# A change to a kernel

A Trainium2 kernel in raw Bass. Each change is traced through the code before it is run; then its result is given, and at the end why.

## The inputs

From the reference program:

~~~python
D_MODEL = 2048
BATCH = 1
SEQ = 512
DEPTH = 1
GRID_W = 64
CTX_LEN = 256
N_MIXERS = 4
NORM_EPS = 1e-6
D_FF = 4 * D_MODEL
N_ADA = 6
FNO_GROUPS = 4
GMLP_CHUNK = 128
GMLP_HEADS = 16
GMLP_WIDTH = D_MODEL
DIFF_HEADS = 8
DIFF_HEAD_DIM = D_MODEL // DIFF_HEADS // 2
DIFF_BLOCK_Q = 128
ROPE_THETA = 10000.0
GLA_HEADS = 4
GLA_DK = D_MODEL // 2
GLA_DV = D_MODEL
GLA_DK_HEAD = GLA_DK // GLA_HEADS
GLA_DV_HEAD = GLA_DV // GLA_HEADS
GLA_GATE_RANK = 16
GLA_TAU = 16.0
GLA_CHUNK = 64
GLA_IN = 2 * GLA_DK + 2 * GLA_DV + 2 * GLA_GATE_RANK
kernel_name = 'hybrid_interleaved_fourier_gmlp_diffattn_gla_dit'
_drawn_inputs = setup_inputs
def setup_inputs(seed: int = 0) -> dict:
    key = jax.random.key(seed)
    keys = iter(jax.random.split(key, 32))
    f32 = jnp.float32
    d = D_MODEL
    def nrm(shape, scale):
        return jax.random.normal(next(keys), shape, f32) * scale
    def gain(shape):
        return 1.0 + 0.05 * jax.random.normal(next(keys), shape, f32)
    n_a, n_b, n_c, n_d = (_layer_count(m) for m in range(N_MIXERS))
    return {
        'x': nrm((BATCH, SEQ, d), 1.0),
        'c': nrm((BATCH, d), 1.0),
        'ctx': nrm((BATCH, CTX_LEN, d), 1.0),
        'c_ctx': nrm((d,), 1.0),
        'w_ada': nrm((DEPTH, d, N_ADA * d), 0.5 * d ** -0.5),
        'b_ada': nrm((DEPTH, N_ADA * d), 0.02),
        'g_norm_mix': gain((DEPTH, d)),
        'g_norm_ffn': gain((DEPTH, d)),
        'w_ffn_in': nrm((DEPTH, d, D_FF), d ** -0.5),
        'w_ffn_out': nrm((DEPTH, D_FF, d), D_FF ** -0.5),
        'g_final': gain((d,)),
        'fno_w_out': nrm((n_a, d, d), d ** -0.5),
        'gmlp_w_in': nrm((n_b, d, 2 * GMLP_WIDTH), d ** -0.5),
        'gmlp_ln_g': gain((n_b, GMLP_WIDTH)),
        'gmlp_ln_b': nrm((n_b, GMLP_WIDTH), 0.02),
        'gmlp_w_s': nrm((n_b, GMLP_HEADS, GMLP_CHUNK, GMLP_CHUNK), GMLP_CHUNK ** -0.5),
        'gmlp_b_s': gain((n_b, GMLP_HEADS, GMLP_CHUNK)),
        'gmlp_w_out': nrm((n_b, GMLP_WIDTH, d), GMLP_WIDTH ** -0.5),
        'diff_w_in': nrm((n_c, d, 3 * d), d ** -0.5),
        'diff_lambda': nrm((n_c, 4, DIFF_HEAD_DIM), 0.1),
        'diff_subln_g': gain((n_c, 2 * DIFF_HEAD_DIM)),
        'diff_w_out': nrm((n_c, d, d), d ** -0.5),
        'gla_w_in': nrm((n_d, d, GLA_IN), d ** -0.5),
        'gla_w_gate_up': nrm((n_d, 2, GLA_GATE_RANK, GLA_DK), GLA_GATE_RANK ** -0.5),
        'gla_b_gate': nrm((n_d, 2, GLA_DK), 0.1),
        'gla_norm_g': gain((n_d, GLA_DV_HEAD)),
        'gla_w_out': nrm((n_d, GLA_DV, d), GLA_DV ** -0.5),
    }
def setup_inputs(seed=0):
    import zlib
    import numpy as np
    out = dict(_drawn_inputs(seed))
    spreads = {}
    factors = {'g_norm_mix': 4.867, 'g_norm_ffn': 3.326}
    for name, (base, spread) in spreads.items():
        noise = np.random.default_rng([zlib.crc32(name.encode()), seed]).standard_normal(out[name].shape)
        drawn = base * np.exp(spread * noise) if base else spread * noise
        out[name] = jnp.asarray(drawn.astype(out[name].dtype))
    for name, factor in factors.items():
        out[name] = (out[name] * factor).astype(out[name].dtype)
    return out
~~~

## The kernel

This version passes the check below. Parts that the changes do not touch are left out, as marked.

~~~python
import math
from contextlib import ExitStack
import numpy as np
import concourse.bass as bass
from concourse import mybir
def fourier_ffn_block(nc, x, c, w_ada, vectors, bias_rows, g_final, w_mix, w_ffn_in, w_ffn_out,
                      seq_table, cos_table, sin_table, identity, out):
    F32, F32R = mybir.dt.float32, mybir.dt.float32r
    ALU, ACT = mybir.AluOpType, mybir.ActivationFunctionType
    P = 128
    N, D = x.shape
    FF = w_ffn_in.shape[1]
    TT = N // P
    DT = D // P
    GROUPS = 4
    GD = D // GROUPS
    GT = GD // P
    FT = 3
    HALF = N // 2
    COLS = 512
    UK = 4
    UNIT = UK * COLS
    DB = D // COLS
    CH = 1024
    CHUNKS = FF // CH
    HT = CH // P
    RAW = 4
    WS = 2
# ... lines 29 to 47 stand in the diff
                  ("down", 2, 0), ("down", 2, 1), ("down", 3, 0), ("down", 3, 1)]
    chunk_units = up_units + down_units
    UP_END = [1 + max(j for j, w in enumerate(chunk_units) if w[:2] == ("up", g)) for g in range(HB)]
    DOWN_END = [1 + max(j for j, w in enumerate(chunk_units) if w[:2] == ("down", d)) for d in range(DB)]
    LAST_SCALE = DT - SHARE
    MODS1 = 5
    MODS_READY = MODS1 + 3
    per_up = DT // len(up_units)
    for i, w in enumerate(up_units):
        units += [w] * (i > 0) + [("ada", GATE2, k) for k in range(per_up * i, per_up * (i + 1))]
    units += down_units
    LATER = len(units)
    CU = len(chunk_units)
    assert CU % RAW == 0 and CU % WS == 0 and len(mix_units) % WS == 0
    MU = len(mix_units)
    GATE1_AT = 6
# ... lines 64 to 69 stand in the diff
    weight_order = [w for w in units if w[0] in ("mix", "up", "down")]
    position = {("c0",) + w if w[0] in ("up", "down") else w: u for u, w in enumerate(units)}
    def unit_at(chunk, j):
        if isinstance(chunk, int) and chunk == 0:
            return position[("c0",) + chunk_units[j]]
        return (chunk - 1) * CU + (LATER + j)
    def slot_of(chunk, j):
        return unit_at(0, j) % RAW if isinstance(chunk, int) and chunk == 0 else (LATER + j) % RAW
# ... lines 78 to 90 left out
    with ExitStack() as ctx:
# ... lines 92 to 97 left out
        def place(name, shape, dt, at, skip=0):
            return nc.alloc_sbuf_tensor_at(name, shape, dt, offset=at + 4 * skip)
        at_x, at_acts, at_hid, at_w = (region(TT * D), region(2 * DT * N), region(2 * HT * N),
                                       region(2 * WS * UNIT))
        at_raw, at_gate, at_acc, at_tmp = region(RAW * UNIT), region(D), region(D), region(D)
        xres = place("xres", [P, TT, D], F32, at_x)
        acts = place("acts", [P, DT, 2, N], F32R, at_acts)
        fo = place("fo", [P, DT, 2, N], F32R, at_acts)
        spec = place("spec", [P, DT, N], F32, at_acts, skip=DT * N)
        hid = place("hid", [P, HT, 2, N], F32R, at_hid)
        seqt = place("seqt", [P, 2, TT, N], F32R, at_hid)
# ... lines 109 to 114 stand in the diff
        sint = place("sint", [P, 2, GT, 2 * P], F32R, at_gate)
        raw = place("raw", [P, RAW, UNIT], F32, at_raw)
        gate = place("gate", [P, D], F32, at_gate)
        acc_a = place("acc_a", [P, D], F32, at_acc)
        acc_s = place("acc_s", [P, D], F32, at_gate)
        gfin = place("gfin", [P, D], F32, at_acc)
        gained = place("gained", [P, TT, D], F32, at_acts)
        junk = place("junk", [P, D], F32, at_tmp)
# ... lines 123 to 127 left out
        rows = place("rows", [P, COLS], F32, at_tmp, skip=2 * N + 2 * HALF)
        hmod = place("hmod", [P, 2, N], F32, at_tmp)
        def small(name, shape):
            words = int(np.prod(shape[1:]))
            return place(name, shape, F32, region(words))
        ident = small("ident", [P, P])
        ones = small("ones", [P, P])
        vecs = small("vecs", [P, P])
        vec_t = small("vec_t", [P, P])
        c_rows = small("c_rows", [DT, P])
        c_exp = small("c_exp", [P, DT])
        c_den = small("c_den", [P, DT])
        c_t = small("c_t", [P, DT])
        silu = small("silu", [P, DT])
        at_silu32 = region(DT * 32)
# ... lines 143 to 148 stand in the diff
        ssq = small("ssq", [P, 3, TT])
# ... lines 150 to 161 stand in the diff
        turned = sem("turned")
        vec_ready = sem("vec_ready")
        exp_done = sem("exp_done")
        silu_step = sem("silu_step")
# ... lines 166 to 173 left out
        gemv_step = sem("gemv_step")
        col_sum = sem("col_sum")
        gemv_pe = sem("gemv_pe")
        rows_out, rows_turned = sem("rows_out"), sem("rows_turned")
        scale_sum = sem("scale_sum")
        shift_ready, shift_sum = sem("shift_ready"), sem("shift_sum")
        block0_out = sem("block0_out")
        zero_step = sem("zero_step")
# ... lines 182 to 184 left out
        mod_step = sem("mod_step")
        modp_hi, modp_lo = sem("modp_hi"), sem("modp_lo")
        chan_sum = sem("chan_sum")
# ... lines 188 to 192 left out
        y_read = sem("y_read")
        x_updated = sem("x_updated")
# ... lines 195 to 208 left out
        def _(sp):
# ... lines 210 to 242 left out
            for u, w in enumerate(units):
                if u >= RAW:
                    sp.wait_ge(*consumed(units[u - RAW]))
                load(w, u % RAW)
            with sp.Fori(1, CHUNKS) as chunk:
                for j, w in enumerate(chunk_units):
                    sp.wait_ge(w_lo, chunk * CU + (MU + j - RAW + 1))
                    load(w, slot_of(chunk, j), chunk)
            for t in range(TT):
                sp.wait_ge(y_scaled, t + 1)
                sp.wait_ge(y_normed, t + 1)
                sp.dma_start(out[t * P:(t + 1) * P, :], xres[:, t, :]).then_inc(stored, 16)
# ... lines 255 to 264 stand in the diff
            for d in range(DB - 1):
                cols = slice(COLS * d, COLS * (d + 1))
                pool.wait_ge(x_updated, Y1 + DB * (CHUNKS - 1) + d + 1)
                nc.gpsimd.tensor_tensor(gained[:, :, cols], xres[:, :, cols],
                                        gfin[:, cols].unsqueeze(1).to_broadcast([P, TT, COLS]),
                                        ALU.mult).then_inc(gain_done, 1)
            cols = slice(COLS * (DB - 1), D)
            for t in range(TT):
                if t < TT - 1:
                    pool.wait_ge(tile_updated, TT + t)
                else:
                    pool.wait_ge(x_updated, Y1 + DB * CHUNKS)
# ... lines 277 to 279 left out
        def _(act):
# ... lines 281 to 294 left out
            def table_high(dst, w):
                u = position[w]
                act.wait_ge(raw_full[u % RAW], filled[u])
                words = dst.shape[1] * dst.shape[2]
                nc.scalar.activation(dst, raw[:, u % RAW, 0:words].rearrange("p (a n) -> p a n", a=dst.shape[1]),
                                     ACT.Copy).then_inc(table_hi, 1)
            def evacuate_spec(d):
                act.wait_ge(spec_sum, d + 1)
                nc.scalar.activation(spec[:, d, :], banks[:, d % 4, :], ACT.Copy).then_inc(spec_done, 1)
                if d == LAST_SCALE:
                    rows_of(0)
            def rows_of(i):
# ... lines 307 to 319 stand in the diff
                if g >= 2:
                    act.wait_ge(chan_sum, 2 * (g - 1))
                for d in range(GT * g, GT * (g + 1)):
                    nc.scalar.activation(modp[:, (g + 1) % 2, 0, d % GT, :], spec[:, d, :], ACT.Copy,
                                         scale=mods[:, SCALE1, d:d + 1]).then_inc(modp_hi, 1)
            for q in range(GROUPS):
# ... lines 326 to 343 left out
            def weight_high(slot, full, ws, used):
# ... lines 345 to 347 left out
                nc.scalar.activation(wsp[:, ws, 0, :, :], raw[:, slot, :].rearrange("p (a n) -> p a n", a=UK),
                                     ACT.Copy).then_inc(w_hi, 1)
            def mix_high(n):
                u = position[("mix",) + mix_units[n]]
                weight_high(u % RAW, filled[u], (n + 1) % WS, n - WS + 1 if n >= WS else None)
            for g in range(GROUPS):
                for h in range(2):
# ... lines 355 to 360 stand in the diff
                        act.wait_ge(odd_zero, 1)
                    if s >= 2:
                        act.wait_ge(four_done, FT * (g - 1) + (1 if h == 0 else FT))
                    nc.scalar.activation(odd[:, h, 1:HALF], banks[:, 2 * h + 1, 1:HALF], ACT.Copy)\
                        .then_inc(odd_done, 1)
                    for r in range(0, 1) if h == 0 else range(1, FT):
                        i = FT * g + r
                        act.wait_ge(four_done, i + 1)
                        nc.scalar.activation(fo[:, GT * g + (0, 1, 3)[r], 0, :], four[:, i % 2, :], ACT.Copy)\
                            .then_inc(four_hi, 1)
                act.wait_ge(four_lo, FT * g + 1)
                first, mirror = fo[:, GT * g, :, :], fo[:, GT * g + 2, :, :]
                nc.scalar.activation(mirror[:, :, 1:N], first[:, :, N - 1:0:-1].bitcast(F32), ACT.Copy)\
                    .then_inc(mirrored, 1)
                nc.scalar.activation(mirror[:, :, 0:1], first[:, :, 0:1].bitcast(F32), ACT.Copy)\
# ... lines 376 to 382 stand in the diff
                for t in tiles:
                    if d == DB - 1 and t < TT - 1:
                        act.wait_ge(tile_updated, (TT - 1) * (stage - 1) + t + 1)
                    elif d == DB - 1:
                        act.wait_ge(x_updated, y)
                    if stage_squares[0] > TT:
                        act.wait_ge(sq_done, stage_squares[0])
                    nc.scalar.activation(block_junk[:, :], xres[:, t, COLS * d:COLS * (d + 1)], ACT.Square,
                                         accum_out=ssq_part[:, t, d:d + 1]).then_inc(sq_done, 1)
                    stage_squares[0] += 1
            stage_squares = [TT]
            rows_of(2)
            for n in range(1, MU):
                mix_high(n)
                if n == 5:
                    act.wait_ge(w_used, DT // UK)
                    nc.scalar.activation(gated[:, :, :], banks[:, 0:4, :], ACT.Copy).then_inc(block0_out, 1)
                if n == GATE1_AT + 1:
                    act.wait_ge(col_sum, 1)
                    nc.scalar.activation(gate[:, :].rearrange("p (a n) -> p a n", a=DB),
                                         banks[:, 0:4, :], ACT.Copy).then_inc(gate_ready, 1)
                for d in range(DB - 1):
                    if n == UPDATED[d] + 1:
# ... lines 406 to 415 stand in the diff
                    chunk_high(0, k // UK + 1)
                act.wait_ge(h2_turned, k + 1)
                if k >= 2:
                    act.wait_ge(h2_lo, k - 1)
                nc.scalar.activation(hmod[:, k % 2, :], banks[:, 4 + k % 4, :], ACT.Identity,
                                     scale=mods[:, SCALE2, k:k + 1],
                                     bias=mods[:, SHIFT2, k:k + 1]).then_inc(hmod_done, 1)
                act.wait_ge(hmod_done, k + 1)
                nc.scalar.activation(acts[:, k, 0, :], hmod[:, k % 2, :], ACT.Copy).then_inc(h2_hi, 1)
            def hidden_relu(chunk, g, half):
                h = HALVES * chunk + 2 * g + half
                act.wait_ge(w_used, CU * chunk + (MU + UP_END[g]))
                if half == 0 and g == 0:
                    act.wait_ge(x_updated, Y1 + DB * chunk)
# ... lines 430 to 434 left out
                nc.scalar.activation(relu[:, :, :], banks[:, b:b + 2, :], ACT.Relu).then_inc(h_relu, 1)
            def hidden_high(chunk, g, half):
# ... lines 437 to 439 left out
                nc.scalar.activation(hid[:, t:t + 2, 0, :], square[:, :, :], ACT.Copy).then_inc(h_hi, 1)
            def chunk_body(chunk):
                for j in range(CU):
                    if not (isinstance(chunk, int) and chunk == 0 and j < DT // UK):
                        if j == DT // UK + 1 or j == 2 * (DT // UK) + 1:
                            if j == 2 * (DT // UK) + 1 and isinstance(chunk, int) and chunk == 0:
                                act.wait_ge(col_sum, 4)
                                nc.scalar.activation(gate[:, :].rearrange("p (a n) -> p a n", a=DB),
                                                     banks[:, 0:4, :], ACT.Copy).then_inc(gate_ready, 1)
# ... lines 449 to 460 left out
            def scale_tile(t):
                act.wait_ge(inv_done, 3 + t)
                act.wait_ge(gain_done, DB + t)
# ... lines 464 to 471 left out
        def _(dve):
            nc.vector.memset(ones[:, :], 1.0).then_inc(ones_set, 1)
            dve.wait_ge(turned, 1)
            nc.vector.tensor_copy(c_t[:, :], banks[:, 1, 0:DT]).then_inc(vec_ready, 1)
            nc.vector.tensor_copy(vec_t[:, :], banks[:, 0, 0:P]).then_inc(vec_ready, 1)
            dve.wait_ge(exp_done, 1)
            nc.vector.tensor_scalar(c_den[:, :], c_exp[:, :], 1.0, None, ALU.add).then_inc(silu_step, 1)
            dve.wait_ge(silu_step, 1)
            nc.vector.reciprocal(c_exp[:, :], c_den[:, :]).then_inc(silu_step, 1)
# ... lines 481 to 486 stand in the diff
                dve.wait_ge(sq_done, TT + DB * TT * stage)
                if stage >= 1:
                    nc.vector.tensor_reduce(ssq[:, stage, :], ssq_part[:, :, :], mybir.AxisListType.X, ALU.add)\
                        .then_inc(ssq_sum, 1)
                    dve.wait_ge(ssq_sum, stage)
                nc.vector.tensor_scalar(mean[:, stage, :], ssq[:, stage, :], 1.0 / D, EPS,
                                        ALU.mult, ALU.add).then_inc(mean_done, 1)
# ... lines 494 to 496 left out
            steps = [0]
            def gemv(j, k):
                u = position[("ada", j, k)]
                s = u % RAW
                acc = {SCALE1: acc_s, SHIFT2: acc_b}.get(j, acc_a)
                if k == 0:
                    if j == SHIFT2:
# ... lines 504 to 514 stand in the diff
                steps[0] += 1
            def table_low(dst, hi, w, n):
                u = position[w]
                dve.wait_ge(table_hi, n)
                words = dst.shape[1] * dst.shape[2]
                nc.vector.tensor_tensor(dst, raw[:, u % RAW, 0:words].rearrange("p (a n) -> p a n", a=dst.shape[1]),
                                        hi.bitcast(F32), ALU.subtract).then_inc(table_ready, 1)
            def x_low(q):
                for t in range(TT):
                    dve.wait_ge(xhi_done, TT * q + t + 1)
                    nc.vector.scalar_tensor_tensor(
                        xsp[:, q % 2, 1, t, :], xres[:, t, q * GD:(q + 1) * GD], inv[:, 0, t:t + 1],
                        xsp[:, q % 2, 0, t, :].bitcast(F32), ALU.mult, ALU.subtract).then_inc(xlo_done, 1)
# ... lines 528 to 536 left out
            def add_bias(j, sums):
                nc.vector.tensor_tensor(mods[:, j, :], sums, vec_t[:, j * DT:(j + 1) * DT], ALU.add)\
                    .then_inc(mod_step, 1)
            def times_gain(j, gain):
                nc.vector.scalar_tensor_tensor(mods[:, j, :], mods[:, j, :], 1.0, gain, ALU.add,
                                               ALU.mult).then_inc(mod_step, 1)
            def turned_rows(j, bank):
                dve.wait_ge(vec_ready, 2)
                sums = banks[:, bank, :].rearrange("p (b a r) -> p a b r", b=4, a=4)[:, :, :, 0]
                nc.vector.tensor_tensor(mods[:, j, :].rearrange("p (a b) -> p a b", a=4), sums,
                                        vec_t[:, j * DT:(j + 1) * DT].rearrange("p (a b) -> p a b", a=4),
                                        ALU.add).then_inc(mod_step, 1)
            dve.wait_ge(rows_turned, 1)
            turned_rows(SCALE1, 6)
            dve.wait_ge(mod_step, 1)
            times_gain(SCALE1, vec_t[:, 6 * DT:7 * DT])
            dve.wait_ge(mod_step, 2)
            nc.vector.tensor_scalar(mods[:, SCALE1, :], mods[:, SCALE1, :], NORM, None, ALU.mult)\
                .then_inc(mod_step, 1)
            dve.wait_ge(mod_step, 3)
            nc.vector.memset(odd[:, :, 0:1], 0.0).then_inc(odd_zero, 1)
            def spec_low(g):
                for d in range(GT * g, GT * (g + 1)):
                    dve.wait_ge(modp_hi, d + 1)
                    nc.vector.scalar_tensor_tensor(
                        modp[:, (g + 1) % 2, 1, d % GT, :], spec[:, d, :], mods[:, SCALE1, d:d + 1],
                        modp[:, (g + 1) % 2, 0, d % GT, :].bitcast(F32), ALU.mult, ALU.subtract).then_inc(modp_lo, 1)
# ... lines 564 to 582 left out
            spec_low(0)
            spec_low(1)
            def weight_low(slot, ws, n):
                dve.wait_ge(w_hi, n + 1)
# ... lines 587 to 608 stand in the diff
                                        ALU.add).then_inc(zero_step, 1)
                dve.wait_ge(rows_turned, 3)
                dve.wait_ge(zero_step, 1)
                sums = banks[:, 7, 0:FT * P].rearrange("p (b g r) -> p g b r", b=FT, g=GROUPS)[:, :, :, 0]
                tiles = zero_freq[:, :].rearrange("p (g i) -> p g i", g=GROUPS)
                nc.vector.tensor_tensor(tiles[:, :, 0:2], tiles[:, :, 0:2], sums[:, :, 0:2], ALU.add)\
                    .then_inc(zero_step, 1)
                nc.vector.tensor_tensor(tiles[:, :, 2:4], tiles[:, :, 2:4], sums[:, :, 0:3:2], ALU.add)\
                    .then_inc(zero_step, 1)
                dve.wait_ge(zero_step, 3)
                nc.vector.tensor_copy(fo[:, :, 0, 0], zero_freq[:, :]).then_inc(zero_step, 1)
                dve.wait_ge(zero_step, 4)
                nc.vector.tensor_tensor(fo[:, :, 1, 0], zero_freq[:, :], fo[:, :, 0, 0].bitcast(F32),
                                        ALU.subtract).then_inc(zero_step, 1)
            def update_x(y, b, d, gates, done, source=None):
                dve.wait_ge(w_used, done)
                dve.wait_ge(gate_ready, gates)
                if not isinstance(y, int) or y >= 1:
                    dve.wait_ge(x_updated, y)
                cols = slice(COLS * d, COLS * (d + 1))
                nc.vector.tensor_tensor(gated[:, :, :], banks[:, b:b + 4, :] if source is None else source,
                                        gate[:, cols].unsqueeze(1).to_broadcast([P, TT, COLS]),
                                        ALU.mult).then_inc(y_read, 1)
                dve.wait_ge(y_read, y + 1)
                nc.vector.tensor_tensor(xres[:, :, cols], xres[:, :, cols], gated[:, :, :],
                                        ALU.add).then_inc(x_updated, 1)
            def update_tiles(i, y, gates, done, after=None):
                d = DB - 1
                before = (TT - 1) * CHUNKS * i
                cols = slice(COLS * d, COLS * (d + 1))
                dve.wait_ge(gate_ready, gates)
                dve.wait_ge(x_updated, y)
                for t in range(TT):
                    last = t == TT - 1
                    if last:
                        dve.wait_ge(w_used, done)
                    else:
                        dve.wait_ge(tile_sum, before + t + 1)
                    nc.vector.tensor_tensor(gated[:, t, :], banks[:, 4 + t, :], gate[:, cols], ALU.mult)\
                        .then_inc(y_read if last else tile_gated, 1)
                    if last:
                        dve.wait_ge(y_read, y + 1)
                    else:
                        dve.wait_ge(tile_gated, (TT - 1) * i + t + 1)
                    nc.vector.tensor_tensor(xres[:, t, cols], xres[:, t, cols], gated[:, t, :], ALU.add)\
# ... lines 654 to 688 stand in the diff
                for k in range(per_up * j, per_up * (j + 1)):
                    gemv(GATE2, k)
            for k in range(DT):
                if k % UK == UK - 1 and k < DT - 1:
                    j = k // UK + 1
                    weight_low(slot_of(0, j), (j + 1) % WS, MU + j)
# ... lines 695 to 711 left out
            def chunk_body(chunk):
                first = isinstance(chunk, int) and chunk == 0
# ... lines 714 to 734 left out
            def scale_half(t):
                dve.wait_ge(inv_done, 3 + t)
                dve.wait_ge(gain_done, DB + t)
                nc.vector.tensor_scalar(xres[:, t, D // 2:], gained[:, t, D // 2:], inv[:, 2, t:t + 1], None,
                                        ALU.mult).then_inc(y_normed, 1)
            def invert_tile(t):
                if t >= 1:
                    scale_half(t - 1)
                dve.wait_ge(sq_done, TT + DB * TT + (DB - 1) * TT + t + 1)
# ... lines 744 to 746 left out
                nc.vector.tensor_scalar(mean[:, 2, t:t + 1], ssq[:, 2, t:t + 1], 1.0 / D, EPS,
                                        ALU.mult, ALU.add).then_inc(mean_done, 1)
# ... lines 749 to 753 left out
        def _(pe):
            def product(bank, w_hi_ap, w_lo_ap, m_hi, m_lo, first, last):
                nc.tensor.matmul(bank, w_hi_ap, m_hi, start=first, stop=False)
                nc.tensor.matmul(bank, w_hi_ap, m_lo, start=False, stop=False)
                return nc.tensor.matmul(bank, w_lo_ap, m_hi, start=False, stop=last)
            pe.wait_ge(const_in, 48)
# ... lines 760 to 777 stand in the diff
            pe.wait_ge(table_ready, 1)
            for d in range(DT):
                q = d // GT
# ... lines 781 to 783 left out
                cols = slice(P * (d % GT), P * (d % GT + 1))
                for t in range(TT):
                    mm = product(banks[:, d % 4, :], xsp[:, q % 2, 0, t, cols], xsp[:, q % 2, 1, t, cols],
# ... lines 787 to 800 stand in the diff
                for d in range(DT):
# ... lines 802 to 817 stand in the diff
                pe.wait_ge(modp_lo, GT * (g + 1))
                for h in range(2):
                    if g >= 1:
                        pe.wait_ge(four_done, FT * (g - 1) + (1 if h == 0 else FT))
                    if g == 0 and h == 1:
                        pe.wait_ge(mod_step, 1)
                    for kind, bank in ((0, 0),) if h == 0 else ((1, 2), (2, 6)):
                        cols = slice(P * kind, P * (kind + 1))
                        for d in range(GT):
                            product(banks[:, bank, 0:HALF + 2], cost[:, 0, d, cols], cost[:, 1, d, cols],
                                    modp[:, (g + 1) % 2, 0, d, 0:HALF + 2], modp[:, (g + 1) % 2, 1, d, 0:HALF + 2],
                                    d == 0, d == GT - 1)
                    cols = slice(P * h, P * (h + 1))
                    for d in range(GT):
                        mm = product(banks[:, 2 * h + 1, 0:HALF], sint[:, 0, d, cols], sint[:, 1, d, cols],
                                     modp[:, (g + 1) % 2, 0, d, HALF:], modp[:, (g + 1) % 2, 1, d, HALF:],
# ... lines 834 to 840 stand in the diff
                pe.wait_ge(shift_ready, 1)
                for d in range(GT):
                    for part in range(2):
                        for g in range(GROUPS):
                            mm = nc.tensor.matmul(banks[32 * g:32 * (g + 1), 5, 0:FT * P],
                                                  shift32[:, GT * g + d, :], cost[:, part, d, :].bitcast(F32),
                                                  start=(d == 0 and part == 0), stop=(d == GT - 1 and part == 1))
                mm.then_inc(shift_sum, 1)
            def token_unit(b, ws, n, left, q, k_tiles, by_tile=False, tiles=range(TT), steps={}):
                pe.wait_ge(w_lo, n + 1)
                for i in range(TT):
                    t = tiles[i]
                    if i in steps:
                        steps[i]()
                    tok = slice(P * t, P * (t + 1))
                    for kk in range(UK):
                        k = UK * q + kk
                        mm = product(banks[:, b + t, :], left[:, k, 0, tok], left[:, k, 1, tok],
                                     wsp[:, ws, 0, kk, :], wsp[:, ws, 1, kk, :], k == 0, k == k_tiles - 1)
# ... lines 860 to 866 stand in the diff
                        pe.wait_ge(zero_step, 5)
                    elif d == 2:
# ... lines 869 to 880 stand in the diff
            def turn_tokens(k):
                if k >= 4:
                    pe.wait_ge(hmod_done, k - 3)
                for t in range(TT):
                    mm = nc.tensor.matmul(banks[:, 4 + k % 4, P * t:P * (t + 1)],
                                          xres[:, t, P * k:P * (k + 1)], diag[:, t, :], start=(t == 0), stop=True,
# ... lines 887 to 897 stand in the diff
                    n = MU + CU * chunk + j
                    b = 4 * (a % 2)
                    if what == "up":
                        if q == 0:
                            pe.wait_ge(y_read, Y1 + DB * chunk - 1 + a)
                            if first and a == 0:
                                pe.wait_ge(mod_step, MODS_READY)
                        pe.wait_ge(w_lo, n + 1)
                        for kk in range(UK):
# ... lines 907 to 911 left out
                            for f in range(4):
                                cols = slice(P * f, P * (f + 1))
                                mm = product(banks[:, b + f, :], wsp[:, (j + 1) % WS, 0, kk, cols],
                                             wsp[:, (j + 1) % WS, 1, kk, cols], acts[:, k, 0, :], acts[:, k, 1, :],
                                             k == 0, k == DT - 1)
# ... lines 917 to 924 stand in the diff
                            if a < 2:
                                pe.wait_ge(h_relu, HALVES * chunk + 2 * (a + 1))
                            else:
                                pe.wait_ge(y_read, Y1 + DB * chunk + a - 1)
# ... lines 929 to 971 left out
~~~

## The check

Each version is built for the chip and then run in the instruction-level simulator with its race detector on. The run must end, and the outputs must be finite and agree with the reference within bounds. A version can fail by a data race, a semaphore race, a deadlock, NaN or inf, wrong values, a read of memory that it has not written, or a refusal by the build. The simulator fills memory that was never written with NaN and refuses most reads of bytes that still belong to an earlier tile. The race detector takes semaphore waits and drains, with what follows from them, as order. Queue order serves between TensorE's matmuls and transposes, except in the row-tile case below; on another engine it does not order a compute instruction's write after an earlier compute instruction's read, whatever the distance. It also counts as data races, when nothing orders them, two engines on one PSUM bank and 32-partition quadrant, reads included; two matmuls from different row tiles of one tiling mode into one bank and quadrant; and two Pool instructions in which different Q7 cores both read or both write the same 16 partitions, the cores being counted from each operand's start partition. A wait on an engine's compute instruction covers its earlier compute instructions. Most reads of SBUF or PSUM bytes last written under another tensor's name are refused, padding included.

## Change 1, to the kernel above

~~~diff
--- before.py
+++ after.py
@@ -29,19 +29,21 @@
     EPS = 1e-6
     NORM = 1.0 / math.sqrt(N * GD)
     assert N == GD == COLS and D == UNIT
+    LATE = 5
     SHARE = 4
     SHIFT1, SCALE1, GATE1, SHIFT2, SCALE2, GATE2 = range(6)
     units = [("seq",)] + [("ada", SCALE1, k) for k in range(DT)]
     units += [("cos",), ("sin",)] + [("ada", SHIFT1, k) for k in range(DT)]
     mix_units = [(d, q) for d in range(DB) for q in range(GROUPS)]
     others = [("ada", j, k) for j in (GATE1, SHIFT2, SCALE2) for k in range(DT)]
-    between = [3, 3, 2] * 5 + [len(others)]
+    between = [3] * 5 + [2] + [3] * 4 + [2] + [3] * 4 + [LATE]
+    assert sum(between) == len(others)
     runs = []
     for i, w in enumerate(mix_units):
         runs.append(others[:between[i]])
         others = others[between[i]:]
-        units += [("mix",) + w] + runs[-1]
-    units.insert(len(units) - len(runs[-1]) + 4, ("up", 0, 0))
+        units.insert(len(units) - 2 * (i == 0), ("mix",) + w)
+        units += [("up", 0, 0)] * (i == len(mix_units) - 1) + runs[-1]
     HB = CH // COLS
     up_units = [("up", g, q) for g in range(HB) for q in range(DT // UK)]
     down_units = [("down", 0, 0), ("down", 1, 0), ("down", 0, 1), ("down", 1, 1),
@@ -64,6 +66,7 @@
     UPDATED = [8, 9, 13]
     pe_order = [("ada", SCALE1, k) for k in range(DT) if k % SHARE == SHARE - 1]
     pe_order += [("ada", SHIFT1, k) for k in range(DT)]
+    pe_order += [("ada", SCALE2, k) for k in range(DT - LATE, DT)]
     ada_order = [w for w in units if w[0] == "ada" and w not in pe_order]
     SCALE1_STEPS = sum(w[1] == SCALE1 for w in ada_order)
     table_order = [("seq",), ("cos",), ("sin",)]
@@ -109,6 +112,7 @@
         modp = place("modp", [P, 2, 2, GT, N], F32R, at_hid)
         acc_b = place("acc_b", [P, D], F32, at_hid, skip=2 * HT * N - D)
         diag = place("diag", [P, TT, P], F32, at_hid)
+        rows_late = place("rows_late", [P, COLS], F32, at_hid, skip=TT * P)
         wsp = place("wsp", [P, WS, 2, UK, COLS], F32R, at_w)
         xsp = place("xsp", [P, 2, 2, TT, GD], F32R, at_w)
         cost = place("cost", [P, 2, GT, 3 * P], F32R, at_w)
@@ -143,6 +147,7 @@
         silu32 = place("silu32", [P, DT, 32], F32, at_silu32)
         block_junk = place("block_junk", [P, COLS], F32, at_silu32)
         shift32 = place("shift32", [P, DT, 32], F32, at_silu32)
+        silu_late = small("silu_late", [P, LATE, 32])
         zero_freq = small("zero_freq", [P, DT])
         ssq_part = small("ssq_part", [P, TT, DB])
         mods = small("mods", [P, 6, DT])
@@ -150,12 +155,11 @@
         rms = small("rms", [P, 3, TT])
         mean = small("mean", [P, 3, TT])
         inv = small("inv", [P, 3, TT])
-        brow = gate[0:1, :]
         banks = ctx.enter_context(nc.psum_tensor("banks", [P, 8, COLS], F32))
         def sem(name):
             return ctx.enter_context(nc.semaphore(name))
         const_in = sem("const_in")
-        brow_in = sem("brow_in")
+        acc_zero, brow_in = sem("acc_zero"), sem("brow_in")
         x_in = [sem(f"x_in{t}") for t in range(TT)]
         raw_full = [sem(f"raw_full{s}") for s in range(RAW)]
         ones_set = sem("ones_set")
@@ -255,10 +259,12 @@
             sp.wait_ge(stored, 16 * TT)
         @block.gpsimd
         def _(pool):
-            pool.wait_ge(chan_sum, GROUPS * 2)
-            pool.dma_start(brow, bias_rows[0:1, :]).then_inc(brow_in, 16)
-            pool.wait_ge(x_updated, DB)
-            pool.dma_start(brow, bias_rows[1:2, :]).then_inc(brow_in, 16)
+            for i in range(2):
+                if i == 1:
+                    pool.wait_ge(col_sum, 3)
+                nc.gpsimd.memset(acc_a[:, :], 0.0).then_inc(acc_zero, 1)
+                pool.wait_ge(acc_zero, i + 1)
+                pool.dma_start(acc_a[0:1, :], bias_rows[i:i + 1, :]).then_inc(brow_in, 16)
             pool.wait_ge(col_sum, 4)
             pool.dma_start(gfin[:, :], g_final.to_broadcast([P, D])).then_inc(gfin_in, 16)
             pool.wait_ge(gfin_in, 16)
@@ -307,13 +313,16 @@
                 if i == 0:
                     act.wait_ge(scale_sum, 1)
                 elif i == 1:
-                    act.wait_ge(gemv_pe, len(pe_order))
+                    act.wait_ge(gemv_pe, len(pe_order) - LATE)
+                elif i == 2:
+                    act.wait_ge(shift_sum, 1)
                 else:
-                    act.wait_ge(shift_sum, 1)
+                    act.wait_ge(col_sum, 3)
                 if i >= 1:
                     act.wait_ge(rows_turned, i)
-                width = COLS if i < 2 else FT * P
-                nc.scalar.activation(rows[:, 0:width], banks[:, (4, 5, 5)[i], 0:width], ACT.Copy)\
+                width = FT * P if i == 2 else COLS
+                nc.scalar.activation((rows if i < 3 else rows_late)[:, 0:width],
+                                     banks[:, (4, 5, 5, 1)[i], 0:width], ACT.Copy)\
                     .then_inc(rows_out, 1)
             def spec_high(g):
                 act.wait_ge(mod_step, 3)
@@ -355,6 +364,7 @@
                     if g == GROUPS - 1 and h == 1:
                         act.wait_ge(spec_sum, DT)
                         mix_high(0)
+                        rows_of(1)
                     s = 2 * g + h
                     act.wait_ge(chan_sum, s + 1)
                     if s == 0:
@@ -376,7 +386,6 @@
                     .then_inc(mirrored, 1)
                 if g + 2 < GROUPS:
                     spec_high(g + 2)
-            rows_of(1)
             def block_squares(stage, d, y, tiles=range(TT)):
                 if d < DB - 1:
                     act.wait_ge(x_updated, y)
@@ -406,10 +415,10 @@
                         block_squares(1, d, d + 1)
             def chunk_high(chunk, j):
                 weight_high(slot_of(chunk, j), full_at(chunk, j), (j + 1) % WS, MU + CU * chunk + j - WS + 1)
-            block_squares(1, DB - 1, DB, (0, 1))
             chunk_high(0, 0)
-            block_squares(1, DB - 1, DB, (2, 3))
+            block_squares(1, DB - 1, DB)
             root(1)
+            rows_of(3)
             act.wait_ge(mod_step, MODS_READY)
             for k in range(DT):
                 if k % UK == UK - 1 and k < DT - 1:
@@ -481,6 +490,7 @@
             dve.wait_ge(silu_step, 2)
             nc.vector.tensor_tensor(silu[:, :], c_t[:, :], c_exp[:, :], ALU.mult).then_inc(silu_step, 1)
             dve.wait_ge(silu_step, 3)
+            nc.vector.tensor_copy(silu_late[:, :, :], silu[:, DT - LATE:].unsqueeze(2).to_broadcast([P, LATE, 32]))
             nc.vector.tensor_copy(silu32[:, :, :], silu[:, :].unsqueeze(2).to_broadcast([P, DT, 32]))\
                 .then_inc(silu_ready, 1)
             def inverse(stage):
@@ -504,11 +514,14 @@
                         dve.wait_ge(chan_sum, 2 * GROUPS)
                     elif j in (SCALE2, GATE2):
                         dve.wait_ge(col_sum, {SCALE2: 1, GATE2: 3}[j])
+                    if j in (GATE1, GATE2):
+                        dve.wait_ge(brow_in, 16 * (1 + (j == GATE2)))
                 dve.wait_ge(raw_full[s], filled[u])
-                if k == 0:
+                if k == 0 and j not in (GATE1, GATE2):
                     ins = nc.vector.tensor_scalar(acc[:, :], raw[:, s, :], silu[:, 0:1], None, ALU.mult)
                 else:
-                    dve.wait_ge(gemv_step, steps[0])
+                    if steps[0] >= 1:
+                        dve.wait_ge(gemv_step, steps[0])
                     ins = nc.vector.scalar_tensor_tensor(acc[:, :], raw[:, s, :], silu[:, k:k + 1], acc[:, :],
                                                          ALU.mult, ALU.add)
                 ins.then_inc(gemv_step, 1)
@@ -587,22 +600,24 @@
                 nc.vector.tensor_tensor(wsp[:, ws, 1, :, :],
                                         raw[:, slot, :].rearrange("p (a n) -> p a n", a=UK),
                                         wsp[:, ws, 0, :, :].bitcast(F32), ALU.subtract).then_inc(w_lo, 1)
+            def shift_vector():
+                dve.wait_ge(rows_turned, 2)
+                turned_rows(SHIFT1, 7)
+                dve.wait_ge(mod_step, 4)
+                nc.vector.tensor_scalar(mods[:, SHIFT1, :], mods[:, SHIFT1, :], N * NORM, None, ALU.mult)\
+                    .then_inc(mod_step, 1)
+                dve.wait_ge(mod_step, MODS1)
+                nc.vector.tensor_copy(shift32[:, :, :], mods[:, SHIFT1, :].unsqueeze(2).to_broadcast([P, DT, 32]))\
+                    .then_inc(shift_ready, 1)
             def mix_low(n):
                 weight_low(position[("mix",) + mix_units[n]] % RAW, (n + 1) % WS, n)
             for i in range(GROUPS * FT):
                 if i == GROUPS * FT - 2:
                     mix_low(0)
+                    shift_vector()
                 four_tile(i)
                 if i % FT == FT - 1 and i // FT + 2 < GROUPS:
                     spec_low(i // FT + 2)
-            dve.wait_ge(rows_turned, 2)
-            turned_rows(SHIFT1, 7)
-            dve.wait_ge(mod_step, 4)
-            nc.vector.tensor_scalar(mods[:, SHIFT1, :], mods[:, SHIFT1, :], N * NORM, None, ALU.mult)\
-                .then_inc(mod_step, 1)
-            dve.wait_ge(mod_step, MODS1)
-            nc.vector.tensor_copy(shift32[:, :, :], mods[:, SHIFT1, :].unsqueeze(2).to_broadcast([P, DT, 32]))\
-                .then_inc(shift_ready, 1)
             def shift_token():
                 dve.wait_ge(mirrored, 2 * GROUPS)
                 nc.vector.tensor_tensor(zero_freq[:, :], fo[:, :, 0, 0].bitcast(F32), fo[:, :, 1, 0].bitcast(F32),
@@ -654,35 +669,31 @@
                         .then_inc(x_updated if last else tile_updated, 1)
                     if after is not None:
                         after(t)
-            def run_gemvs(n, first=0, last=DT):
-                for _, j, k in runs[n][first:last]:
+            def run_gemvs(n):
+                for _, j, k in runs[n]:
                     gemv(j, k)
             for n in range(MU):
                 if n >= 1:
                     mix_low(n)
                 if n == 1:
                     shift_token()
-                run_gemvs(n, 0, 2 if n == MU - 1 else DT)
+                if n < MU - 1:
+                    run_gemvs(n)
                 if n in UPDATED:
                     y = UPDATED.index(n)
                     if y == 0:
                         dve.wait_ge(block0_out, 1)
                     update_x(y, 4 * (y % 2), y, 1, (y + 1) * (DT // UK), gated[:, :, :] if y == 0 else None)
-            def between_tiles(t):
-                if t == 2:
-                    weight_low(slot_of(0, 0), 1, MU)
-                else:
-                    first = {0: 2, 1: 3, 3: 4}[t]
-                    run_gemvs(MU - 1, first, first + 1)
-            update_tiles(0, DB - 1, 1, MU, between_tiles)
+            weight_low(slot_of(0, 0), 1, MU)
+            update_tiles(0, DB - 1, 1, MU)
             inverse(1)
             nc.vector.tensor_tensor(diag[:, :, :], ident[:, :].unsqueeze(1).to_broadcast([P, TT, P]),
                                     inv[:, 1, :].unsqueeze(2).to_broadcast([P, TT, P]), ALU.mult)\
                 .then_inc(diag_ready, 1)
-            run_gemvs(MU - 1, 5)
-            dve.wait_ge(col_sum, 3)
+            dve.wait_ge(col_sum, 2)
             add_bias(SHIFT2, banks[:, 0, 0:DT])
-            add_bias(SCALE2, banks[:, 0, DT:2 * DT])
+            dve.wait_ge(rows_turned, 4)
+            turned_rows(SCALE2, 2)
             dve.wait_ge(mod_step, MODS_READY - 1)
             times_gain(SCALE2, vec_t[:, 7 * DT:8 * DT])
             def gate2(j):
@@ -760,18 +771,26 @@
             nc.tensor.transpose(banks[:, 0, 0:P], vecs[:, :], ident[:, :])
             nc.tensor.transpose(banks[:, 1, 0:DT], c_rows[:, :], ident[0:DT, 0:DT]).then_inc(turned, 1)
             pe.wait_ge(vec_ready, 2)
-            def gemv_rows(i, k):
-                u = position[("ada", (SCALE1, SHIFT1)[i], k)]
+            def gemv_rows(j, k):
+                u = position[("ada", j, k)]
+                bank, first = {SCALE1: (4, SHARE - 1), SHIFT1: (5, 0), SCALE2: (1, DT - LATE)}[j]
+                silus = silu_late[:, k - DT + LATE, :] if j == SCALE2 else silu32[:, k, :]
                 pe.wait_ge(raw_full[u % RAW], filled[u])
                 for a in range(4):
-                    mm = nc.tensor.matmul(banks[32 * a:32 * (a + 1), 4 + i, :], silu32[:, k, :],
-                                          raw[:, u % RAW, COLS * a:COLS * (a + 1)], start=(k == (SHARE - 1, 0)[i]),
-                                          stop=(i == 1 and k == DT - 1))
+                    mm = nc.tensor.matmul(banks[32 * a:32 * (a + 1), bank, :], silus,
+                                          raw[:, u % RAW, COLS * a:COLS * (a + 1)], start=(k == first),
+                                          stop=(j == SHIFT1 and k == DT - 1))
                 mm.then_inc(gemv_pe, 1)
+            def add_share(bank, acc):
+                for a in range(4):
+                    mm = nc.tensor.matmul(banks[32 * a:32 * (a + 1), bank, :], ones[:, 0:32],
+                                          acc[:, COLS * a:COLS * (a + 1)], start=False, stop=True)
+                return mm
             def turn_rows(i, bank, blocks=4):
                 pe.wait_ge(rows_out, i + 1)
+                source = rows if i < 3 else rows_late
                 for b in range(blocks):
-                    mm = nc.tensor.transpose(banks[:, bank, P * b:P * (b + 1)], rows[:, P * b:P * (b + 1)],
+                    mm = nc.tensor.transpose(banks[:, bank, P * b:P * (b + 1)], source[:, P * b:P * (b + 1)],
                                              ident[:, :])
                 mm.then_inc(rows_turned, 1)
             pe.wait_ge(silu_ready, 1)
@@ -787,14 +806,11 @@
                                  seqt[:, 0, t, :], seqt[:, 1, t, :], t == 0, t == TT - 1)
                 mm.then_inc(spec_sum, 1)
                 if d % SHARE == 0:
-                    gemv_rows(0, d + SHARE - 1)
+                    gemv_rows(SCALE1, d + SHARE - 1)
                 if d == LAST_SCALE:
                     pe.wait_ge(ones_set, 1)
                     pe.wait_ge(gemv_step, SCALE1_STEPS)
-                    for a in range(4):
-                        mm = nc.tensor.matmul(banks[32 * a:32 * (a + 1), 4, :], ones[:, 0:32],
-                                              acc_s[:, COLS * a:COLS * (a + 1)], start=False, stop=True)
-                    mm.then_inc(scale_sum, 1)
+                    add_share(4, acc_s).then_inc(scale_sum, 1)
                 if d == LAST_SCALE + 1:
                     turn_rows(0, 6)
             def column_sums(acc, bank, col):
@@ -802,16 +818,14 @@
                     mm = nc.tensor.matmul(banks[:, bank, col + d:col + d + 1], acc[:, P * d:P * (d + 1)],
                                           ones[:, 0:1], start=(d == 0 and col == 0), stop=True, skip_group_check=True)
                 mm.then_inc(col_sum, 1)
-            def row_sums(acc, bank, rows):
-                pe.wait_ge(brow_in, 16 * rows)
+            def row_sums(acc, bank):
                 for d in range(DB):
-                    cols = slice(COLS * d, COLS * (d + 1))
-                    nc.tensor.matmul(banks[:, bank + d, :], ones[0:1, :], brow[0:1, cols], start=True, stop=False)
-                    mm = nc.tensor.matmul(banks[:, bank + d, :], ones[:, :], acc[:, cols], start=False, stop=True)
+                    mm = nc.tensor.matmul(banks[:, bank + d, :], ones[:, :], acc[:, COLS * d:COLS * (d + 1)],
+                                          start=True, stop=True)
                 mm.then_inc(col_sum, 1)
             shift_tiles = list(range(DT))
             for _ in range(2):
-                gemv_rows(1, shift_tiles.pop(0))
+                gemv_rows(SHIFT1, shift_tiles.pop(0))
             pe.wait_ge(table_ready, 3)
             pe.wait_ge(spec_done, DT)
             for g in range(GROUPS):
@@ -834,7 +848,7 @@
                                      d == 0, d == GT - 1)
                     mm.then_inc(chan_sum, 1)
                     for k in shift_tiles[:2]:
-                        gemv_rows(1, shift_tiles.pop(0))
+                        gemv_rows(SHIFT1, shift_tiles.pop(0))
             assert not shift_tiles
             turn_rows(1, 7)
             def transform_shift():
@@ -860,7 +874,9 @@
                     if by_tile and t < TT - 1:
                         mm.then_inc(tile_sum, 1)
                 mm.then_inc(w_used, 1)
-            shift_steps = {0: transform_shift, 1: lambda: turn_rows(2, 7, FT), 3: lambda: pe.wait_ge(zero_step, 5)}
+            transform_shift()
+            shift_steps = {1: lambda: turn_rows(2, 7, FT), 3: lambda: pe.wait_ge(zero_step, 5)}
+            late_steps = {i: lambda k=DT - LATE + i - 1: gemv_rows(SCALE2, k) for i in range(1, TT)}
             for n, (d, q) in enumerate(mix_units):
                 if q == 0:
                     if d == 1:
@@ -869,12 +885,14 @@
                         pe.wait_ge(gate_ready, 1)
                     elif d == 3:
                         pe.wait_ge(y_read, 2)
+                if n == MU - 1:
+                    pe.wait_ge(y_read, DB - 1)
                 if n == GATE1_AT:
                     pe.wait_ge(block0_out, 1)
                     pe.wait_ge(gemv_step, SCALE1_STEPS + DT)
-                    row_sums(acc_a, 0, 1)
+                    row_sums(acc_a, 0)
                 token_unit(4 * (d % 2), (n + 1) % WS, n, fo, q, DT, by_tile=n == MU - 1,
-                           tiles=(1, 2, 3, 0) if n == 0 else range(TT), steps=shift_steps if n == 0 else {})
+                           tiles=(1, 2, 3, 0) if n == 0 else range(TT), steps={0: shift_steps, MU - 1: late_steps}.get(n, {}))
             pe.wait_ge(y_read, DB - 1)
             pe.wait_ge(gemv_step, SCALE1_STEPS + 2 * DT)
             column_sums(acc_b, 0, 0)
@@ -887,11 +905,14 @@
                                           skip_group_check=True)
                 mm.then_inc(h2_turned, 1)
             LEAD = 3
+            gemv_rows(SCALE2, DT - 2)
             pe.wait_ge(diag_ready, 1)
             for k in range(LEAD):
                 turn_tokens(k)
-            pe.wait_ge(gemv_step, SCALE1_STEPS + 3 * DT)
-            column_sums(acc_a, 0, DT)
+            gemv_rows(SCALE2, DT - 1)
+            pe.wait_ge(gemv_step, SCALE1_STEPS + 3 * DT - LATE)
+            add_share(1, acc_a).then_inc(col_sum, 1)
+            turn_rows(3, 2)
             def chunk_body(chunk):
                 first = isinstance(chunk, int) and chunk == 0
                 for j, (what, a, q) in enumerate(chunk_units):
@@ -917,8 +938,8 @@
                         mm.then_inc(w_used, 1)
                         if first and j == len(up_units) - 1:
                             pe.wait_ge(h_relu, 2)
-                            pe.wait_ge(gemv_step, SCALE1_STEPS + 4 * DT)
-                            row_sums(acc_a, 0, 2)
+                            pe.wait_ge(gemv_step, SCALE1_STEPS + 4 * DT - LATE)
+                            row_sums(acc_a, 0)
                             pe.wait_ge(gate_ready, 2)
                     else:
                         if q == 0:
~~~

### Trace

1. Hunks in order.
- Units: LATE=5, `between` rewritten, mix 0 inserted two units earlier, up(0,0) placed after mix 15. `raw` slots and their counts move.
- `pe_order` gains SCALE2 k=11..15.
- New tensors `rows_late` (hid region) and `silu_late`; `brow` dropped; new semaphore `acc_zero`.
- Pool: memset `acc_a`, then DMA the bias into its row 0, twice.
- ACT: `rows_of` gets a fourth case (bank 1) and `rows_of(1)` moves earlier; the last block's squares become one call.
- DVE: `silu_late` copy, GATE gemvs accumulate from k=0, `shift_vector` moves before four_tile(10), weight_low for up(0,0) moves, SCALE2 comes from bank 2.
- PE: general `gemv_rows`, `add_share`, `row_sums` without bias matmul, `transform_shift` before mix 0, late gemvs, new `gemv_step` counts.

2. Unit counts. `between` has 5+1+4+1+4+1=16 entries summing to 15+2+12+2+12+5=48, so the assert holds. Positions: seq 0, SCALE1 1..16, tables 17 and 18, SHIFT1 0..13 at 19..32, mix 0 at 33, SHIFT1 14 and 15 at 34 and 35, GATE1 0..2 at 36..38, mix 1 at 39. Mix 15 is at 93, up(0,0) at 94, SCALE2 11..15 at 95..99, GATE2 0 at 100. The total is 131. `runs[15]` is exactly SCALE2 11..15, and `if n < MU - 1` skips it on DVE.

3. Do the consumption counts agree? PE consumes SCALE1 3,7,11,15, then SHIFT1 0..15, then SCALE2 11,12,13 (mix 15, i=1..3), 14 and 15. That is `pe_order`. `late_steps` binds k as a default, giving 11,12,13. DVE steps are 12+16+16+11+16, matching `SCALE1_STEPS + 3 * DT - LATE` = 55 and 71. GATE1 ends in run 5, before PE's wait for 28 at n=6 is needed. SHIFT2 ends in run 11. The body of `consumed` is left out; these lists are its visible inputs.

4. Can loading deadlock? Unit 33 waits for SHIFT1 10, 34 for SHIFT1 11, 35 for SHIFT1 12; PE pops 14 and 15 after chan_sum 7, needing nothing from mix 0. Unit 37 waits for mix 0's w_lo. Near the end, 97 waits for mix 15's w_lo, already reached inside that token unit. Unit 98 waits for w_lo 17: `weight_low(slot_of(0, 0), 1, MU)` now precedes update_tiles, and ACT's `chunk_high(0, 0)` precedes its squares and needs only unit 94's load and w_used 15. Unit 99 waits for gemv_pe 21. No cycle.

5. `rows_of(1)` at s=7 waits for `len(pe_order) - LATE` = 20, met at PE's s=6. DVE at i=10 does mix_low(0), then waits for rows_turned 2. PE's s=7 needs four_done 9 and modp_lo 16, both already supplied (spec_low(3) ran after tile 5). `turn_rows(1,7)` needs rows_out 2, which ACT gives before its chan_sum 8 wait. The chain ends. `rows` was last read by turn_rows(0), covered by rows_turned 1.

6. `shift_ready` used to follow all twelve four_tiles; now it precedes tiles 10 and 11. Does mix 0 overwrite a bank they read? PE order is tile 1 (bank 1), then `turn_rows(2, 7, FT)`, then banks 2, 3, 0. Its rows_out 3 comes from ACT's rows_of(2), after ACT's waits for four_done 12, so banks 2, 3 and 0 are covered. Bank 1 is the exposed one. It held s=6's sine product; ACT copied it to `odd` before mix_high(0), and w_lo 1 follows that. The body of four_tile is left out, but PE's chan loop rewrites banks 0 and 1 after `FT * (g - 1) + 1`, the group's first tile; here tile 9 precedes mix_low(0) on DVE, and w_lo 1 covers it.

7. Tile 1's reads: k=0..3, fo group 0, columns 128..255. ACT's group-0 writes precede mix_high(0), DVE's low parts precede mix_low(0). Column 0 is read last, after `zero_step` 5. Bank 5 for `transform_shift`: ACT's read ends before rows_out 2, and shift_ready follows it.

8. `shift_vector` writes `shift32` over `silu32`. Every silu32 read by PE precedes rows_turned 2; late gemvs read `silu_late`. That copy has no increment of its own, but `silu_ready` is on the next DVE instruction, which covers it. `cost` under wsp half 0: ACT's rows_of(2) waits for shift_sum before mix_high(1).

9. Bias in `acc_a`. The first memset meets no earlier printed user of `at_acc`. The DMA waits for acc_zero 1; DVE waits for brow_in 16 before reading. col_sum runs 1 (GATE1), 2 (SHIFT2), 3 (SCALE2), 4 (GATE2). The second memset waits for 3, after PE's last read; GATE2 waits for brow_in 32. SCALE2 k=0 uses tensor_scalar, so its accumulator starts afresh. All-ones row sums include row 0, so the bias enters each gate once. gfin still waits for col_sum 4.

10. Bank 1 for SCALE2: `if n == MU - 1: pe.wait_ge(y_read, DB - 1)` places it after update_x(2) reads banks 0..3, while mix 15 uses 4..7. DVE reaches y_read 3 at n=13 without PE's n=15. k=11 starts each quadrant; add_share continues. The PSUM page of the Trainium skill says a start clears bits over one bank and the written quadrants, so bank 4..7 groups are untouched.

11. Tail: col_sum 3, ACT copies bank 1 to rows_late, PE transposes to bank 2, rows_turned 4, DVE reads bank 2. ACT's col_sum wait comes after root(1), and DVE produced diag before waiting, so nobody waits in a circle. Bank 0 is read for SHIFT2 after col_sum 2; PE next writes bank 0 after mod_step 8. mod_step gives 6, 7, then 8 as MODS_READY asks. The view [a, b, r=0] selects block 4a+b, as for SCALE1.

12. `rows_late` occupies words 512..1023 of hid, beside diag's 0..511 and below acc_b at 6144. Old modp readers are long finished. hid's overlapping low half is written by DVE after rows_turned 4.

13. Space. Large regions are 55296 words; printed smalls with silu_late's 160 come to 1552. Total 56848 words = 227392 bytes against 229376 active. The base already stands above 208 KiB, so the full 16 KiB scratch is evidently not reserved here. It fits by at most 1984 bytes, less whatever is reserved and any padding in the unseen `region`.

14. Removing brow frees `gate`: ACT's first gate write follows its own chan_sum 8 wait (sint readers) and col_sum 1. The second follows col_sum 4, hence all DVE gate uses for x.

15. Weighing: no fault survives. The riskiest new access is mix 0's tile 1 into bank 1 with four_tiles 10 and 11 outstanding; `pe.wait_ge(w_lo, n + 1)` closes it, backed by rows_out 3 for the other banks. Remaining doubt lies in `consumed`, four_tile and the space margin. The forecast is a pass.

Verdict before the run: it passes the check (chance of passing: 82 in 100).

### Result

The version passed the check.

## Why change 1 passed

A near version failed with a data race:

~~~text
PsumBankConflict: PSUM bank conflict (core 0): Activation READ(banks) and the earlier PE WRITE(banks) both use PSUM bank 5, partitions 0-31, and nothing orders them: the earlier instruction is PE instruction #551 and engine Activation is only synchronized with PE instructions through #526.
Prior Instruction I-2569 :  PE Matmult out=[dt.float32@banks_set+2560:[[4096, 32], [1, 384]]] in=[dt.float32@cost_61_set+1152:[[3072, 128], [1, 384]], dt.float32@shift32_88_set+96:[[512, 128], [1, 32]]] start_tensor_calc=False stop_tensor_calc=False tile_size=(128, 32) tile_position=(0, 0) 
[cut]
~~~

From that version to this one:

~~~diff
--- before.py
+++ after.py
@@ -387,5 +387,4 @@
                 if g + 2 < GROUPS:
                     spec_high(g + 2)
-            rows_of(1)
             def block_squares(stage, d, y, tiles=range(TT)):
                 if d < DB - 1:
~~~

The easiest place to break is PSUM bank 5, used first for the SHIFT1 row sums and then by `transform_shift`. Change 1 reads the sums once, at `g == GROUPS - 1 and h == 1`. The chain runs: ACT's copy, rows_out 2, PE's `turn_rows(1, 7)`, rows_turned 2, DVE's `shift_vector`, shift_ready, and PE's `pe.wait_ge(shift_ready, 1)` before it rewrites bank 5. ACT's next read, `rows_of(2)`, waits for `shift_sum`, which `transform_shift` raises.

The near version kept the old `rows_of(1)` after the group loop as well. Its waits, gemv_pe 20 and rows_turned 1, were already met by the first call, so it could read bank 5 while PE was writing it. The message fits: the PE write multiplies `cost` by `shift32`, 384 columns on partitions 0-31. Its ACT instruction is not named; likely it is that second call.

The rule is in the check and the PSUM page: two engines on one bank and quadrant need an order. In the kernel before the change the same late call was safe, because it was the only one: rows_turned 2, and so shift_ready, waited for it. A second increment of rows_out would also let `turn_rows(2, 7, FT)` start early (not run). Deleting the late call keeps both orders.

On a chip. No chip run of this version is shown, and a pass in the simulator leaves that open.

The trace in hindsight. The deciding step was 7, "ACT's read ends before rows_out 2, and shift_ready follows it", with step 8's shift_sum wait for the next read. Step 15 named mix 0's tile 1 into bank 1 as the riskiest new access, while the near run broke at bank 5, which the trace had closed. 

Recounted: 131 units, 20 gemv_pe before the late five, 55 and 71 gemv_step, 227392 bytes before padding and reserves. Steps 3, 6 and 13 leaned on left-out `consumed`, `four_tile` and `region`; the pass settles, for the simulator, the doubts about them.

To carry over. When a PSUM read is moved earlier so that the bank's next writer can start sooner, check that the old read is gone, and that each later read of the bank is ordered after the new writer, as the wait for `shift_sum` does here.
